# A change to a kernel

A Trainium2 kernel in Tile. Each change is traced through the code before it is run; then its result is given, and at the end why.

## The inputs

From the reference program:

~~~python
D_MODEL = 1024
BATCH = 1
SEQ = 512
DEPTH = 2
HEAD_DIM = 64
A_Q_HEADS = 8
A_KV_HEADS = 2
A_GROUP = A_Q_HEADS // A_KV_HEADS
WINDOW = 128
BLOCK = 128
ROPE_THETA = 500000.0
ROPE_DIM = HEAD_DIM // 4
A_WIDTH = A_Q_HEADS * HEAD_DIM
KV_WIDTH = A_KV_HEADS * HEAD_DIM
B_GROUPS = 8
B_GROUP_DIM = 64
B_WIDTH = B_GROUPS * B_GROUP_DIM
CHUNK = 128
EVEN_IN_WIDTH = A_WIDTH + 2 * KV_WIDTH + 2 * B_WIDTH
EVEN_MIX_WIDTH = A_WIDTH + B_WIDTH
POOL_WINDOWS = (2, 4, 8, 16)
POOL_GROUPS = len(POOL_WINDOWS)
POOL_WIDTH = D_MODEL
POOL_GROUP_DIM = POOL_WIDTH // POOL_GROUPS
MEM_LEN = 256
X_HEADS = 4
X_HEAD_DIM = D_MODEL // X_HEADS
N_EXPERTS = 16
N_EXPERT_GROUPS = 4
EXPERTS_PER_GROUP = N_EXPERTS // N_EXPERT_GROUPS
TOP_K = 2
D_EXPERT = D_MODEL // 2
ALPHA = (2.0 * DEPTH) ** 0.25
BETA = (8.0 * DEPTH) ** -0.25
LN_EPS = 1e-5
kernel_name = "hybrid_swa_sgu_pool_memxattn_groupmoe"
~~~

The reference program's inputs, by name, type and shape:

~~~text
x: float32 [1, 512, 1024]
mem: float32 [1, 256, 1024]
positions: int32 [1, 512]
router_w: float32 [1024, 16]
router_bias: float32 [16]
l0_w_in: float32 [1024, 1792]
l0_sinks: float32 [8]
l0_sgu_ln_g: float32 [512]
l0_sgu_ln_b: float32 [512]
l0_sgu_w: float32 [8, 128, 128]
l0_sgu_b: float32 [8, 128]
l0_w_out: float32 [1024, 1024]
l0_ln1_g: float32 [1024]
l0_ln1_b: float32 [1024]
l0_xq: float32 [1024, 1024]
l0_xkv: float32 [1024, 2048]
l0_xo: float32 [1024, 1024]
l0_ln2_g: float32 [1024]
l0_ln2_b: float32 [1024]
l0_e_gate: float32 [16, 1024, 512]
l0_e_up: float32 [16, 1024, 512]
l0_e_down: float32 [16, 512, 1024]
l0_ln3_g: float32 [1024]
l0_ln3_b: float32 [1024]
l1_w_in: float32 [1024, 1024]
l1_pool_w: float32 [4, 256, 256]
l1_pool_scale: float32 [1024]
l1_w_out: float32 [1024, 1024]
l1_ln1_g: float32 [1024]
l1_ln1_b: float32 [1024]
l1_xq: float32 [1024, 1024]
l1_xkv: float32 [1024, 2048]
l1_xo: float32 [1024, 1024]
l1_ln2_g: float32 [1024]
l1_ln2_b: float32 [1024]
l1_e_gate: float32 [16, 1024, 512]
l1_e_up: float32 [16, 1024, 512]
l1_e_down: float32 [16, 512, 1024]
l1_ln3_g: float32 [1024]
l1_ln3_b: float32 [1024]
~~~

## The kernel

This version passes the check below.

~~~python
import math
from contextlib import ExitStack
import concourse.bass as bass
import concourse.tile as tile
from concourse import mybir
from concourse._compat import with_exitstack
from concourse.bass import ds
from concourse.masks import make_identity
F32 = mybir.dt.float32
F32R = mybir.dt.float32r
BF = mybir.dt.bfloat16
I32 = mybir.dt.int32
AF = mybir.ActivationFunctionType
ALU = mybir.AluOpType
AX = mybir.AxisListType
PSUM = bass.MemoryType.PSUM
DRAM = bass.MemoryType.DRAM
D = 1024
KC = D // 128
SEQ = 512
NT = SEQ // 128
MEM = 256
NE = 16
DE = 512
ALPHA = 4.0 ** 0.25
EPS = 1e-5
NEG = -1.0e30
LOW = -3.0e38
SKIP = 8192
UNITS = 42
MM_BANKS = 4
MOE_DEPTH = 14
INV_FREQ = [1.0, 0.1939227432012558, 0.03760603070259094, 0.007292664609849453,
            0.0014142135623842478, 0.00027424818236552154, 5.3182957344688475e-05,
            1.0313385246263351e-05]
def two_pi_parts():
    parts, rest = [], 2.0 * math.pi
    for _ in range(3):
        m, e = math.frexp(rest)
        p = math.ldexp(math.floor(m * 256.0), e - 8)
        parts.append(p)
        rest -= p
    return parts + [rest]
def dram_rows(ap, n):
    return bass.AP(tensor=ap.tensor, offset=ap.offset, ap=[[0, 128], [1, n]])
@with_exitstack
def kernel_body(ctx: ExitStack, tc: tile.TileContext, I, out, stop=None):
    nc = tc.nc
    pool = lambda name, bufs, **kw: ctx.enter_context(tc.tile_pool(name=name, bufs=bufs, **kw))
    consts = pool("consts", 1)
    units = pool("units", UNITS)
    small = pool("small", 2)
    mmp = pool("mm", MM_BANKS, space=PSUM)
    tpp = pool("tp", 8 - MM_BANKS, space=PSUM)
    dram = pool("scratch", 1, space=DRAM)
    act = nc.scalar.activation
    vec = nc.vector
    mm = nc.tensor.matmul
    transpose = nc.tensor.transpose
    def unit(shape, dt=F32, name="u"):
        return units.tile(shape, dt, name=name, tag="u")
    def mmt(name="mm"):
        return mmp.tile([128, 512], F32, name=name, tag="mm")
    def tpt(name="tp"):
        return tpp.tile([128, 4, 128], F32, name=name, tag="tp")
    def sm(shape, dt=F32, name="sm", bufs=None):
        bufs = bufs or (1 if name[:2] in ("r_", "r4", "r1", "o_") else 2)
        return small.tile(shape, dt, name=name, tag=name, bufs=bufs)
    def tok(t):
        return slice(t * 128, (t + 1) * 128)
    class Stream:
        def __init__(self):
            self.specs, self.span, self.raw = [], {}, {}
            self.loaded = self.taken = 0
            self.depth = 8
        def plan(self, key, w):
            k, n = w.shape
            a = 1024 // n
            first = len(self.specs)
            for i in range(0, k // 128, a):
                self.specs.append((w[i * 128:(i + a) * 128].rearrange("(j p) n -> p j n", p=128), a, n))
            self.span[key] = (first, len(self.specs))
        def pump(self, upto):
            while self.loaded < min(upto, len(self.specs)):
                ap, a, n = self.specs[self.loaded]
                raw = unit([128, a, n], name="raw")
                nc.sync.dma_start(raw, ap)
                self.raw[self.loaded] = raw
                self.loaded += 1
        def take(self, key):
            first, end = self.span[key]
            assert first == self.taken, key
            parts = []
            for i in range(first, end):
                self.pump(i + 1 + self.depth)
                raw = self.raw.pop(i)
                _, a, n = self.specs[i]
                hi = unit([128, a, n], F32R, name="whi")
                act(hi, raw, AF.Copy)
                lo = unit([128, a, n], F32R, name="wlo")
                vec.tensor_sub(lo, raw, hi.bitcast(F32))
                parts += [(hi[:, j], lo[:, j]) for j in range(a)]
            self.taken = end
            return parts
    W = Stream()
    halves = lambda key, w, c0=0: [W.plan((key, n), w[:, c0 + n * 512:c0 + (n + 1) * 512]) for n in range(2)]
    def plan():
        w_in = I["l0_w_in"]
        W.plan("q", w_in[:, 0:512])
        W.plan("kv", w_in[:, 512:768])
        W.plan("bv", w_in[:, 1280:1792])
        W.plan("bu", w_in[:, 768:1280])
        halves("l0_k", I["l0_xkv"])
        for p in ("l0_", "l1_"):
            if p == "l1_":
                halves("l1_v", I["l1_xkv"], D)
                W.plan(("w_in", 1), I["l1_w_in"][:, 512:])
                W.plan(("w_in", 0), I["l1_w_in"][:, :512])
                W.plan("pool_w", I["l1_pool_w"].rearrange("g c d -> (g c) d"))
            halves(p + "w_out", I[p + "w_out"])
            if p == "l0_":
                W.plan(("l0_v", 0), I["l0_xkv"][:, D:D + 512])
            halves(p + "xq", I[p + "xq"])
            if p == "l0_":
                W.plan(("l0_v", 1), I["l0_xkv"][:, D + 512:])
            halves(p + "xo", I[p + "xo"])
            if p == "l0_":
                halves("l1_k", I["l1_xkv"])
            wg, wu, wd = I[p + "e_gate"], I[p + "e_up"], I[p + "e_down"]
            W.plan((p, "g", 0), wg[0])
            W.plan((p, "u", 0), wu[0])
            for e in range(NE):
                if e + 1 < NE:
                    W.plan((p, "g", e + 1), wg[e + 1])
                W.plan((p, "d", e), wd[e])
                if e + 1 < NE:
                    W.plan((p, "u", e + 1), wu[e + 1])
    plan()
    ident = consts.tile([128, 128], F32, name="ident")
    make_identity(nc, ident)
    X = []
    for t in range(NT):
        x = consts.tile([128, D], F32, name=f"x{t}")
        nc.sync.dma_start(x, I["x"][0, tok(t)])
        X.append(x)
    W.pump(4)
    half_neg = consts.tile([128, 16], F32, name="half_neg")
    vec.memset(half_neg, -0.5)
    class Split:
        def __init__(self, n=SEQ, name="xT"):
            self.per = 1024 // n
            self.h = [unit([128, self.per, n], F32R, name + "h") for _ in range(KC // self.per)]
            self.l = [unit([128, self.per, n], F32R, name + "l") for _ in range(KC // self.per)]
        def hi(self, k, s=slice(None)):
            return self.h[k // self.per][:, k % self.per, s]
        def lo(self, k, s=slice(None)):
            return self.l[k // self.per][:, k % self.per, s]
    def split_to(hi, lo, src):
        act(hi, src, AF.Copy)
        vec.tensor_sub(lo, src, hi.bitcast(F32))
    def transpose_split(rows, dst, t, chunks=range(KC)):
        s = tok(t)
        step = min(dst.per, 4)
        for c0 in chunks[::4]:
            tp = tpt()
            for j in range(4):
                transpose(tp[:, j], rows(c0 + j), ident)
            for j in range(0, 4, step):
                i, o = (c0 + j) // dst.per, (c0 + j) % dst.per
                split_to(dst.h[i][:, o:o + step, s], dst.l[i][:, o:o + step, s], tp[:, j:j + step])
    def x_rows(t):
        return lambda c: X[t][:, c * 128:(c + 1) * 128]
    def mm3(ps, sh, sl, mh, ml, first, last):
        mm(ps, sh, mh, start=first, stop=False)
        mm(ps, sh, ml, start=False, stop=False)
        mm(ps, sl, mh, start=False, stop=last)
    def rows_together(xT, w, n, evac):
        acc = [mmt() for _ in range(NT)]
        for k in range(KC):
            h, l = w[k]
            for t in range(NT):
                mm3(acc[t][:, :n], xT.hi(k, tok(t)), xT.lo(k, tok(t)), h, l, k == 0, k == KC - 1)
        for t in range(NT):
            evac(t, acc[t][:, :n])
    def rows_of_tile(xT, w, n, t):
        ps = mmt()[:, :n]
        for k in range(KC):
            h, l = w[k]
            mm3(ps, xT.hi(k, tok(t)), xT.lo(k, tok(t)), h, l, k == 0, k == KC - 1)
        return ps
    def cols(xT, w, evac, order=range(KC)):
        acc = [mmt() for _ in range(4)]
        for i, k in enumerate(order):
            h, l = w[k]
            for m in range(4):
                s = tok(m)
                mm3(acc[m], h[:, s], l[:, s], xT.hi(k), xT.lo(k), i == 0, i == KC - 1)
        for m in range(4):
            evac(m, acc[m])
    class Norm:
        def __init__(self, g, b):
            self.g = unit([128, D], name="ln_g")
            nc.gpsimd.dma_start(self.g, dram_rows(g, D))
            self.b = unit([128, D], name="ln_b")
            nc.gpsimd.dma_start(self.b, dram_rows(b, D))
            self.st = {}
        def stats(self, t, n):
            if t not in self.st:
                self.st[t] = sm([128, 2, 6], name="ln_st", bufs=5)
            vec.bn_stats(self.st[t][:, n], X[t][:, n * 512:(n + 1) * 512])
        def residual(self, t, n, ps):
            xs = X[t][:, n * 512:(n + 1) * 512]
            vec.scalar_tensor_tensor(xs, xs, ALPHA, ps, op0=ALU.mult, op1=ALU.add)
            self.stats(t, n)
        def norm(self, t):
            x = X[t]
            mv = sm([128, 2], name="ln_mv", bufs=4)
            vec.bn_aggr(mv, self.st[t])
            rs = sm([128, 2], name="ln_rs", bufs=4)
            vec.tensor_scalar_add(rs[:, 0:1], mv[:, 1:2], EPS)
            nc.gpsimd.tensor_tensor(rs[:, 1:2], rs[:, 0:1], half_neg[:, 0:1], op=ALU.pow)
            vec.scalar_tensor_tensor(x, x, mv[:, 0:1], self.g, op0=ALU.subtract, op1=ALU.mult)
            vec.scalar_tensor_tensor(x, x, rs[:, 1:2], self.b, op0=ALU.mult, op1=ALU.add)
    def project_and_norm(xT, key, ln, then):
        rows_together(xT, W.take((key, 0)), 512, lambda t, ps: ln.residual(t, 0, ps))
        w = W.take((key, 1))
        for t in range(NT):
            ln.residual(t, 1, rows_of_tile(xT, w, 512, t))
            ln.norm(t)
            then(t)
    def mem_split():
        mT = Split(MEM, "memT")
        for t in range(2):
            rows = unit([128, D], name="mem")
            nc.gpsimd.dma_start(rows, I["mem"][0, tok(t)])
            transpose_split(lambda c: rows[:, c * 128:(c + 1) * 128], mT, t)
        return mT
    def mem_keys(key, mT, kT):
        for n in range(2):
            w = W.take((key, n))
            for m in range(4):
                ps = mmt()[:, :MEM]
                s = tok(m)
                for k in range(KC):
                    h, l = w[k]
                    mm3(ps, h[:, s], l[:, s], mT.hi(k), mT.lo(k), k == 0, k == KC - 1)
                act(kT[n][:, m], ps, AF.Copy)
                yield
    def mem_values(key, mT, v):
        for n in range(2):
            w = W.take((key, n))
            for t in range(2):
                act(v[t][:, n * 512:(n + 1) * 512], rows_of_tile(mT, w, 512, t), AF.Copy)
                yield
    def steps(gen, n):
        for _ in range(n):
            next(gen, None)
    def rope_tables():
        pos_i = sm([128, NT], I32, name="pos_i", bufs=1)
        nc.gpsimd.dma_start(pos_i, I["positions"][0].rearrange("(t p) -> p t", p=128))
        pos = sm([128, NT], name="pos", bufs=1)
        vec.tensor_copy(pos, pos_i)
        inv = sm([128, 8], name="inv", bufs=1)
        for j, f in enumerate(INV_FREQ):
            nc.gpsimd.memset(inv[:, j:j + 1], f)
        ang = sm([128, NT, 8], name="ang", bufs=1)
        vec.tensor_tensor(ang, pos[:, :, None].to_broadcast([128, NT, 8]),
                          inv[:, None, :].to_broadcast([128, NT, 8]), op=ALU.mult)
        magic = 12582912.0
        cs = []
        for name, quarter in (("cos", 0.25), ("sin", 0.0)):
            n = sm([128, NT, 8], name="turns")
            vec.tensor_scalar(n, ang, 1.0 / (2.0 * math.pi), quarter, op0=ALU.mult, op1=ALU.add)
            vec.tensor_scalar_add(n, n, magic)
            vec.tensor_scalar_add(n, n, -magic)
            r = sm([128, NT, 8], name="angle")
            src = ang
            for p in two_pi_parts():
                vec.scalar_tensor_tensor(r, n, -p, src, op0=ALU.mult, op1=ALU.add)
                src = r
            if quarter:
                vec.tensor_scalar_add(r, r, math.pi / 2.0)
            vec.tensor_scalar(r, r, 3.1415925, -3.1415925, op0=ALU.min, op1=ALU.max)
            o = consts.tile([128, NT, 2, 8], F32, name=name)
            for i in range(2):
                act(o[:, :, i], r, AF.Sin)
            cs.append(o)
        return cs
    def even_mixer(xT):
        qr = [unit([128, 2, 512], name="q") for _ in range(2)]
        kv = unit([128, NT, 256], name="kv")
        rows_together(xT, W.take("q"), 512, lambda t, ps: act(qr[t // 2][:, t % 2], ps, AF.Copy))
        cos, sin = rope_tables()
        w = W.take("kv")
        for t in range(NT):
            act(kv[:, t], rows_of_tile(xT, w, 256, t), AF.Copy)
        sk8 = consts.tile([128, 8], F32, name="sinks8")
        nc.gpsimd.dma_start(sk8, dram_rows(I["l0_sinks"], 8))
        sk = consts.tile([128, 2, 4], F32, name="sinks")
        vec.tensor_copy(sk.rearrange("p g (a c) -> p g a c", a=2), sk8.rearrange("p (g c a) -> p g a c", g=2, c=2))
        mask = consts.tile([128, 256], F32, name="band")
        nc.gpsimd.memset(mask, 0.0)
        nc.gpsimd.affine_select(mask[:, :128], mask[:, :128], pattern=[[1, 128]], base=0, channel_multiplier=-1,
                                compare_op=ALU.is_gt, fill=NEG)
        nc.gpsimd.affine_select(mask[:, 128:], mask[:, 128:], pattern=[[-1, 128]], base=0, channel_multiplier=1,
                                compare_op=ALU.is_ge, fill=NEG)
        qT = [unit([128, 2, SEQ], name="qT") for _ in range(2)]
        kT = unit([128, 2, SEQ], name="kTd")
        bv = [unit([128, 2, 512], name="bv") for _ in range(2)]
        bu = [unit([128, 2, 512], name="bu") for _ in range(2)]
        mixA = [unit([128, 2, 512], name="mixA") for _ in range(2)]
        def rotate(t):
            hq = qr[t // 2][:, t % 2].rearrange("p (h d) -> p h d", d=64)
            hk = kv[:, t, 0:128].rearrange("p (h d) -> p h d", d=64)
            rc, rs = (sm([128, 10, 16], name="rope_" + i, bufs=1) for i in "cs")
            for h, a, b in ((hq, 0, 8), (hk, 8, 10)):
                bc = lambda x: x[:, t].rearrange("p a b -> p (a b)")[:, None, :].to_broadcast([128, b - a, 16])
                vec.tensor_tensor(rc[:, a:b], h[:, :, 0:16], bc(cos), op=ALU.mult)
                vec.tensor_tensor(rs[:, a:b], h[:, :, 0:16], bc(sin), op=ALU.mult)
                vec.tensor_tensor(h[:, :, 0:8], rc[:, a:b, 0:8], rs[:, a:b, 8:16], op=ALU.subtract)
                vec.tensor_tensor(h[:, :, 8:16], rc[:, a:b, 8:16], rs[:, a:b, 0:8], op=ALU.add)
            kd = sm([128, 2, 2, 64], name="kd")
            for i in range(2):
                vec.tensor_copy(kd[:, :, i], hk)
            tp = tpt()
            for c in range(4):
                transpose(tp[:, c], qr[t // 2][:, t % 2, c * 128:(c + 1) * 128], ident)
            for g in range(2):
                act(qT[g][:, :, tok(t)], tp[:, 2 * g:2 * g + 2], AF.Copy)
            tp = tpt()
            for g in range(2):
                transpose(tp[:, g], kd[:, g].rearrange("p a b -> p (a b)"), ident)
            act(kT[:, :, tok(t)], tp[:, 0:2], AF.Copy)
        def scores(b, g):
            s = tok(b)
            nk = 256 if b else 128
            ks = slice((b + 1) * 128 - nk, (b + 1) * 128)
            S = unit([128, 4, 256], name="S")
            for a in range(2):
                p3 = mmt().rearrange("p (c k) -> p c k", c=2)
                pr = slice(a * 64, (a + 1) * 64)
                for c in range(2):
                    mm(p3[:, c, :nk], qT[g][pr, c, s], kT[pr, g, ks], start=True, stop=True)
                vec.scalar_tensor_tensor(
                    S[:, 2 * a:2 * a + 2, :nk], p3[:, :, :nk], 0.125,
                    mask[:, None, 256 - nk:].to_broadcast([128, 2, nk]), op0=ALU.mult, op1=ALU.add)
            m = sm([128, 4], name="at_m")
            vec.tensor_reduce(m, S[:, :, :nk], axis=AX.X, op=ALU.max)
            vec.tensor_tensor(m, m, sk[:, g], op=ALU.max)
            nm = sm([128, 2, 4], name="at_nm")
            vec.tensor_scalar_mul(nm[:, 0], m, -1.0)
            vec.tensor_tensor(nm[:, 1], sk[:, g], m, op=ALU.subtract)
            den = sm([128, 3, 4], name="at_den")
            act(den[:, 1], nm[:, 1], AF.Exp)
            for i in range(4):
                act(S[:, i, :nk], S[:, i, :nk], AF.Exp, bias=nm[:, 0, i:i + 1], accum_out=den[:, 0, i:i + 1])
            vec.tensor_tensor(den[:, 2], den[:, 0], den[:, 1], op=ALU.add)
            vec.reciprocal(den[:, 2], den[:, 2])
            return b, g, S, den
        def values(b, g, S, den):
            blocks = [b - 1, b] if b else [b]
            nb = len(blocks)
            PT = unit([128, 4, 2, 128], name="PT")
            for h2 in range(2):
                tp = tpt()
                for i in range(2):
                    for kb in range(nb):
                        transpose(tp[:, 2 * i + kb], S[:, 2 * h2 + i, kb * 128:(kb + 1) * 128], ident)
                src = tp.rearrange("p (i k) q -> p i k q", i=2)[:, :, :nb]
                if h2:
                    vec.tensor_copy(PT[:, 2 * h2:2 * h2 + 2, :nb], src)
                else:
                    act(PT[:, 2 * h2:2 * h2 + 2, :nb], src, AF.Copy)
            pv = tpt("pv").rearrange("p a b -> p (a b)")
            for i in range(4):
                for j, kb in enumerate(blocks):
                    mm(pv[:, i * 64:(i + 1) * 64], PT[:, i, j], kv[:, kb, 128 + g * 64:192 + g * 64],
                       start=j == 0, stop=j == nb - 1)
            vec.tensor_tensor(
                mixA[b // 2][:, b % 2, g * 256:(g + 1) * 256].rearrange("p (c a d) -> p a c d", a=2, c=2),
                pv[:, 0:256].rearrange("p (a c d) -> p a c d", a=2, c=2),
                den[:, 2].rearrange("p (a c) -> p a c", a=2)[:, :, :, None].to_broadcast([128, 2, 2, 64]),
                op=ALU.mult)
        def dense():
            for key, dst in (("bv", bv), ("bu", bu)):
                w = W.take(key)
                for t in range(NT):
                    act(dst[t // 2][:, t % 2], rows_of_tile(xT, w, 512, t), AF.Gelu_apprx_tanh)
                    yield
        fill = dense()
        pend = None
        rotate(0)
        for b in range(NT):
            if b + 1 < NT:
                rotate(b + 1)
            for g in range(2):
                s = scores(b, g)
                steps(fill, 1)
                if pend:
                    values(*pend)
                pend = s
        gbt = unit([128, 2, 512], name="sgu_gb")
        nc.gpsimd.dma_start(gbt[:, 0], dram_rows(I["l0_sgu_ln_g"], 512))
        nc.gpsimd.dma_start(gbt[:, 1], dram_rows(I["l0_sgu_ln_b"], 512))
        bs = consts.tile([128, 8], F32, name="sgu_b")
        nc.gpsimd.dma_start(bs, I["l0_sgu_b"].rearrange("g t -> t g"))
        ws = unit([128, 8, 128], name="sgu_w")
        nc.gpsimd.dma_start(ws, I["l0_sgu_w"].rearrange("g t s -> t g s"))
        nc.gpsimd.affine_select(ws, ws, pattern=[[0, 8], [-1, 128]], base=0, channel_multiplier=1,
                                compare_op=ALU.is_ge, fill=0.0)
        values(*pend)
        wsT = unit([128, 8, 128], name="sgu_wT")
        for q in range(2):
            tp = tpt()
            for j in range(4):
                transpose(tp[:, j], ws[:, 4 * q + j], ident)
            act(wsT[:, 4 * q:4 * q + 4], tp, AF.Copy)
        memT = mem_split()
        mem_kT = [unit([128, 4, MEM], name="mkT") for _ in range(2)]
        fill = mem_keys("l0_k", memT, mem_kT)
        mT = Split(name="mixT")
        def gate(t):
            v2, u2 = bv[t // 2][:, t % 2], bu[t // 2][:, t % 2]
            v3 = v2.rearrange("p (g c) -> p g c", g=8)
            st = sm([128, 8, 6], name="sgu_st")
            mv = sm([128, 8, 2], name="sgu_mv")
            for g in range(8):
                vec.bn_stats(st[:, g], v3[:, g])
                vec.bn_aggr(mv[:, g], st[:, g])
            rs = sm([128, 2, 8], name="sgu_rs")
            vec.tensor_scalar_add(rs[:, 0], mv[:, :, 1], EPS)
            nc.gpsimd.tensor_tensor(rs[:, 1], rs[:, 0], half_neg[:, :8], op=ALU.pow)
            bc = lambda a: a[:, :, None].to_broadcast([128, 8, 64])
            vec.tensor_tensor(v3, v3, bc(mv[:, :, 0]), op=ALU.subtract)
            vec.tensor_tensor(v3, v3, bc(rs[:, 1]), op=ALU.mult)
            vec.tensor_tensor(v2, v2, gbt[:, 0], op=ALU.mult)
            vec.tensor_tensor(v2, v2, gbt[:, 1], op=ALU.add)
            ps = mmt()
            for g in range(8):
                mm(ps[:, g * 64:(g + 1) * 64], wsT[:, g], v3[:, g], start=True, stop=True)
            vec.tensor_tensor(v3, ps.rearrange("p (g c) -> p g c", g=8), bc(bs), op=ALU.add)
            vec.tensor_tensor(u2, u2, v2, op=ALU.mult)
        for t in range(NT):
            gate(t)
            transpose_split(lambda c: mixA[t // 2][:, t % 2, c * 128:(c + 1) * 128], mT, t, range(4))
            steps(fill, 2)
            transpose_split(lambda c: bu[t // 2][:, t % 2, (c - 4) * 128:(c - 3) * 128], mT, t, range(4, 8))
        steps(fill, 9)
        return mT, memT, mem_kT
    def odd_mixer(xT):
        inv = consts.tile([128, 16], F32, name="inv_count")
        for j in range(16):
            nc.gpsimd.memset(inv[:, j:j + 1], 1.0 / (j + 1))
        psc = consts.tile([128, KC], F32, name="pool_scale")
        nc.gpsimd.dma_start(psc, I["l1_pool_scale"].rearrange("(c p) -> p c", p=128))
        pT = Split(name="poolT")
        def pooled(g, h):
            win = 2 << g
            src, sh = h, 1
            while sh < win:
                d = unit([128, 2, SEQ], name="sums")
                vec.tensor_copy(d[:, :, :sh], src[:, :, :sh])
                vec.tensor_tensor(d[:, :, sh:], src[:, :, sh:], src[:, :, :SEQ - sh], op=ALU.add)
                src, sh = d, 2 * sh
            edge = src[:, :, :win - 1]
            vec.tensor_tensor(edge, edge, inv[:, None, :win - 1].to_broadcast([128, 2, win - 1]), op=ALU.mult)
            vec.tensor_tensor(edge, edge, h[:, :, :win - 1], op=ALU.subtract)
            rest = src[:, :, win - 1:]
            vec.scalar_tensor_tensor(rest, rest, 1.0 / win, h[:, :, win - 1:], op0=ALU.mult, op1=ALU.subtract)
            split_to(pT.h[g], pT.l[g], src)
        hT = {g: unit([128, 2, SEQ], name="hT") for g in (2, 3, 0, 1)}
        for n in (1, 0):
            cols(xT, W.take(("w_in", n)),
                 lambda m, ps: act(hT[2 * n + m // 2][:, m % 2], ps, AF.Copy))
            for g in (2 * n + 1, 2 * n):
                pooled(g, hT[g])
        w = W.take("pool_w")
        mT = Split(name="mapT")
        for g in (3, 2, 1, 0):
            for m in range(2):
                ps = mmt()
                for k in range(2):
                    h, l = w[2 * g + k]
                    mm3(ps, h[:, tok(m)], l[:, tok(m)], pT.hi(2 * g + k), pT.lo(2 * g + k), k == 0, k == 1)
                c = 2 * g + m
                act(mT.hi(c), ps, AF.Copy, scale=psc[:, c:c + 1])
                vec.scalar_tensor_tensor(mT.lo(c), ps, psc[:, c:c + 1], mT.hi(c).bitcast(F32),
                                         op0=ALU.mult, op1=ALU.subtract)
        return mT
    def cross_attention(xT, key, kT, v, fill):
        qT = [unit([128, 2, SEQ], name="xqT") for _ in range(4)]
        for n in range(2):
            cols(xT, W.take((key, n)), lambda m, ps: act(qT[2 * n + m // 2][:, m % 2], ps, AF.Copy))
        PT = [unit([128, 2, SEQ], name="xPT") for _ in range(4)]
        def scores(t):
            S = unit([128, 4, MEM], name="xS")
            m = sm([128, 4], name="x_m")
            nm = sm([128, 4], name="x_nm")
            den = sm([128, 2, 4], name="x_den")
            for hp in range(2):
                ps = mmt().rearrange("p (h k) -> p h k", h=2)
                for i in range(2):
                    h = 2 * hp + i
                    for j in range(2):
                        c = 2 * h + j
                        mm(ps[:, i], qT[h][:, j, tok(t)], kT[c // 4][:, c % 4], start=j == 0, stop=j == 1)
                hs = slice(2 * hp, 2 * hp + 2)
                vec.tensor_reduce(m[:, hs], ps, axis=AX.X, op=ALU.max)
                vec.tensor_scalar_mul(nm[:, hs], m[:, hs], -0.0625)
                for i in range(2):
                    h = 2 * hp + i
                    act(S[:, h], ps[:, i], AF.Exp, bias=nm[:, h:h + 1], scale=0.0625, accum_out=den[:, 0, h:h + 1])
                vec.reciprocal(den[:, 1, hs], den[:, 0, hs])
                for i in range(2):
                    h = 2 * hp + i
                    vec.tensor_scalar_mul(S[:, h], S[:, h], den[:, 1, h:h + 1])
            return S
        def turn(t, S):
            for hp in range(2):
                tp = tpt()
                for i in range(2):
                    for k in range(2):
                        transpose(tp[:, 2 * i + k], S[:, 2 * hp + i, k * 128:(k + 1) * 128], ident)
                for i in range(2):
                    (vec.tensor_copy if i else nc.scalar.copy)(PT[2 * hp + i][:, :, tok(t)], tp[:, 2 * i:2 * i + 2])
        prev = None
        for t in range(NT):
            S = scores(t)
            if prev is not None:
                turn(t - 1, prev)
            prev = S
        turn(NT - 1, prev)
        steps(fill, 9)
        oT = Split(name="oT")
        for h in range(4):
            for j in range(2):
                c = 2 * h + j
                ps = mmt()
                for k in range(2):
                    mm(ps, v[k][:, c * 128:(c + 1) * 128], PT[h][:, k], start=k == 0, stop=k == 1)
                split_to(oT.hi(c), oT.lo(c), ps)
        return oT
    class Tables:
        def __init__(self):
            self.w = consts.tile([128, KC, NE], F32, name="router_w")
            nc.gpsimd.dma_start(self.w, I["router_w"].rearrange("(k p) e -> p k e", p=128))
            self.b = consts.tile([128, NE], F32, name="router_b")
            nc.gpsimd.dma_start(self.b, dram_rows(I["router_bias"], NE))
            small_ints = dict(allow_small_or_imprecise_dtypes=True)
            self.slot = consts.tile([128, 128], F32, name="slot")
            nc.gpsimd.iota(self.slot, pattern=[[1, 128]], base=1, channel_multiplier=0, **small_ints)
            self.desc = consts.tile([128, NE], F32, name="desc")
            nc.gpsimd.iota(self.desc, pattern=[[-1, NE]], base=NE, channel_multiplier=0, **small_ints)
            self.ones = consts.tile([128, 128], BF, name="ones_b")
            nc.gpsimd.memset(self.ones, 1.0)
            self.upto = consts.tile([128, 128], BF, name="upto")
            nc.gpsimd.affine_select(self.upto, self.ones, pattern=[[1, 128]], base=0, channel_multiplier=-1,
                                    compare_op=ALU.is_ge, fill=0.0)
            self.tok = consts.tile([128, NT, NE, 5], BF, name="tokv")
            f = consts.tile([128, 2, NT], F32, name="tokf")
            nc.gpsimd.iota(f[:, 0], pattern=[[0, NT]], base=0, channel_multiplier=1, **small_ints)
            nc.gpsimd.iota(f[:, 1], pattern=[[128, NT]], base=-SKIP, channel_multiplier=0, **small_ints)
            for i in range(2):
                vec.tensor_copy(self.tok[:, :, :, i], f[:, i, :, None].to_broadcast([128, NT, NE]))
            self.xg = []
            for i in range(2):
                xg = consts.tile([128, D], F32, name=f"xg{i}")
                nc.gpsimd.memset(xg, 0.0)
                self.xg.append(xg)
    class Router:
        def __init__(self, p, tb):
            self.p, self.tb = p, tb
            self.x_dram = dram.tile([SEQ, D], F32, name=p + "x")
            self.y_dram = dram.tile([SEQ, D], F32, name=p + "y")
            self.lg = sm([128, NT, NE], name="r_lg")
            self.idx = sm([128, NE], I32, name="r_idx")
            self.ws = sm([128, NE], name="r_ws")
        def tile_in(self, t):
            nc.scalar.dma_start(self.x_dram[tok(t)], X[t])
            xa = unit([128, D], name="xa")
            act(xa, X[t], AF.Copy, scale=ALPHA)
            nc.scalar.dma_start(self.y_dram[tok(t)], xa)
            xT = unit([128, KC, 128], name="rxT")
            for q in range(2):
                tp = tpt()
                for j in range(4):
                    transpose(tp[:, j], X[t][:, (4 * q + j) * 128:(4 * q + j + 1) * 128], ident)
                act(xT[:, 4 * q:4 * q + 4], tp, AF.Copy)
            ps = tpt("lg")[:, 0, :NE]
            for k in range(KC):
                mm(ps, xT[:, k], self.tb.w[:, k], start=k == 0, stop=k == KC - 1)
            vec.tensor_copy(self.lg[:, t], ps)
        def route(self):
            tb = self.tb
            T3 = [128, NT, NE]
            lg = self.lg
            b4 = lambda a: a[:, :, None].to_broadcast(T3)
            tt, red = vec.tensor_tensor, vec.tensor_reduce
            w4 = lambda n: sm([128, NT], name="r4_" + n)
            w16 = lambda n: sm(T3, name="r16_" + n)
            mx = w4("mx")
            red(mx, lg, axis=AX.X, op=ALU.max)
            tt(lg, lg, b4(mx), op=ALU.subtract)
            sc = w16("sc")
            act(sc, lg, AF.Exp)
            total = w4("sum")
            red(total, sc, axis=AX.X, op=ALU.add)
            vec.reciprocal(total, total)
            tt(sc, sc, b4(total), op=ALU.mult)
            bi = w16("bi")
            tt(bi, sc, tb.b[:, None, :].to_broadcast(T3), op=ALU.add)
            bi4 = bi.rearrange("p t (g e) -> p t g e", e=4)
            v = [bi4[:, :, :, i] for i in range(4)]
            q = sm([128, 8, NT, 4], name="r_q")
            tt(q[:, 0], v[0], v[1], op=ALU.max)
            tt(q[:, 1], v[0], v[1], op=ALU.min)
            tt(q[:, 2], v[2], v[3], op=ALU.max)
            tt(q[:, 3], v[2], v[3], op=ALU.min)
            tt(q[:, 4], q[:, 0], q[:, 2], op=ALU.max)
            tt(q[:, 5], q[:, 0], q[:, 2], op=ALU.min)
            tt(q[:, 6], q[:, 1], q[:, 3], op=ALU.max)
            tt(q[:, 5], q[:, 5], q[:, 6], op=ALU.max)
            gs = q[:, 7]
            tt(gs, q[:, 4], q[:, 5], op=ALU.add)
            def first_max(dst, src, n, tag):
                m = w4("m" + tag)
                bc = lambda a: a[:, :, None].to_broadcast([128, NT, n])
                red(m, src, axis=AX.X, op=ALU.max)
                tt(dst, src, bc(m), op=ALU.is_equal)
                tt(dst, dst, tb.desc[:, None, :n].to_broadcast([128, NT, n]), op=ALU.mult)
                red(m, dst, axis=AX.X, op=ALU.max)
                tt(dst, dst, bc(m), op=ALU.is_equal)
            gsel = sm([128, NT, 4], name="r_gsel")
            first_max(gsel, gs, 4, "g")
            rest = sm([128, NT, 4], name="r_rest")
            vec.tensor_scalar(rest, gsel, -LOW, LOW, op0=ALU.mult, op1=ALU.add)
            mb = w16("mb")
            mb4 = mb.rearrange("p t (g e) -> p t g e", e=4)
            b44 = lambda a: a[:, :, :, None].to_broadcast([128, NT, 4, 4])
            tt(mb4, bi4, b44(gsel), op=ALU.mult)
            tt(mb4, mb4, b44(rest), op=ALU.add)
            s1, mk = w16("s1"), w16("mk")
            first_max(s1, mb, NE, "a")
            vec.scalar_tensor_tensor(mb, s1, LOW, mb, op0=ALU.mult, op1=ALU.add)
            first_max(mk, mb, NE, "b")
            tt(mk, mk, s1, op=ALU.add)
            mkb = sm(T3, BF, name="r_mkb")
            vec.tensor_copy(mkb, mk)
            cnt = tpt("cnt")
            for t in range(NT):
                o = cnt[:, 0, t * NE:(t + 1) * NE]
                for u in range(t):
                    mm(o, tb.ones, mkb[:, u], start=u == 0, stop=False)
                mm(o, tb.upto, mkb[:, t], start=t == 0, stop=True)
            tot = cnt[:, 1, :NE]
            for t in range(NT):
                mm(tot, tb.ones, mkb[:, t], start=t == 0, stop=t == NT - 1)
            wt = w16("wt")
            tt(wt, sc, mk, op=ALU.mult)
            den = w4("den")
            red(den, wt, axis=AX.X, op=ALU.add)
            vec.reciprocal(den, den)
            tt(wt, wt, b4(den), op=ALU.mult)
            for i in range(3):
                vec.tensor_copy(tb.tok[:, :, :, 2 + i], wt)
                if i < 2:
                    tt(wt, wt, tb.tok[:, :, :, 2 + i], op=ALU.subtract)
            self.pos = sm(T3, name="r_pos")
            tt(self.pos, cnt[:, 0, :NT * NE].rearrange("p (t e) -> p t e", e=NE), mk, op=ALU.mult)
            most = sm([128, 1], name="r_most")
            red(most, tot, axis=AX.X, op=ALU.max)
            self.most = sm([128, 1], I32, name="r_mosti")
            vec.tensor_copy(self.most, most)
        def one_hot(self, pos):
            oh = sm([128, NT, 128], BF, name="r_oh", bufs=2)
            vec.tensor_tensor(oh, self.tb.slot[:, None, :].to_broadcast([128, NT, 128]),
                              pos.to_broadcast([128, NT, 128]), op=ALU.is_equal)
            return oh
        def rows_of(self, idx, ws, ps):
            row = sm([128, NE], name="r_row")[:, :idx.shape[1]]
            vec.tensor_reduce(row, ps[:, :, 0:2], axis=AX.X, op=ALU.add)
            vec.tensor_scalar_add(idx, row, float(SKIP))
            vec.tensor_reduce(ws, ps[:, :, 2:5], axis=AX.X, op=ALU.add)
        def index(self, es):
            n = len(es)
            ps = tpt("idx").rearrange("p a b -> p (a b)")[:, :8 * n].rearrange("p (e c) -> p e c", c=8)
            for i, e in enumerate(es):
                oh = self.one_hot(self.pos[:, :, e:e + 1])
                for t in range(NT):
                    mm(ps[:, i, :5], oh[:, t], self.tb.tok[:, t, e], start=t == 0, stop=t == NT - 1)
            s = slice(es[0], es[0] + n)
            self.rows_of(self.idx[:, s], self.ws[:, s], ps)
        def fetch(self, xg, idx):
            nc.gpsimd.indirect_dma_start(
                out=xg, out_offset=None, in_=self.x_dram[:],
                in_offset=bass.IndirectOffsetOnAxis(ap=idx, axis=0), bounds_check=SEQ - 1, oob_is_err=False)
        def store(self, ye, idx):
            nc.gpsimd.indirect_dma_start(
                out=self.y_dram[:], out_offset=bass.IndirectOffsetOnAxis(ap=idx, axis=0),
                in_=ye, in_offset=None, bounds_check=SEQ - 1, oob_is_err=False, compute_op=ALU.add)
    def expert_rows(w, xT):
        ps = mmt()
        for k in range(KC):
            mm3(ps, xT.hi(k), xT.lo(k), *w[k], k == 0, k == KC - 1)
        return ps
    def moe(r, before_gate):
        p, tb = r.p, r.tb
        groups = {0: [0], 1: [1], 2: [2, 3], 4: [4, 5, 6, 7], 8: list(range(8, 16))}
        def fetch(e):
            if e < NE:
                r.fetch(tb.xg[e % 2], r.idx[:, e:e + 1])
        def turned(e):
            xT = Split(128, "xgT")
            transpose_split(lambda c: tb.xg[e % 2][:, c * 128:(c + 1) * 128], xT, 0)
            return xT
        def hidden(g_ps, u_ps):
            h = unit([128, DE], name="h")
            act(h, g_ps, AF.Silu)
            vec.tensor_tensor(h, h, u_ps, op=ALU.mult)
            return h
        r.index(groups[0])
        fetch(0)
        r.index(groups[1])
        fetch(1)
        xT = turned(0)
        before_gate()
        g_ps = expert_rows(W.take((p, "g", 0)), xT)
        u_ps = expert_rows(W.take((p, "u", 0)), xT)
        for e in range(NE):
            h = hidden(g_ps, u_ps)
            if e + 2 in groups:
                r.index(groups[e + 2])
            if e + 1 < NE:
                nxt = turned(e + 1)
                fetch(e + 2)
                g_ps = expert_rows(W.take((p, "g", e + 1)), nxt)
            hT = unit([128, 2, 4, 128], F32R, name="hT")
            tp = tpt()
            for j in range(4):
                transpose(tp[:, j], h[:, j * 128:(j + 1) * 128], ident)
            split_to(hT[:, 0], hT[:, 1], tp)
            w = W.take((p, "d", e))
            ye = unit([128, D], name="ye")
            acc = [mmt() for _ in range(2)]
            for k in range(4):
                for n in range(2):
                    s = slice(n * 512, (n + 1) * 512)
                    mm3(acc[n], hT[:, 0, k], hT[:, 1, k], w[k][0][:, s], w[k][1][:, s], k == 0, k == 3)
            for n in range(2):
                act(ye[:, n * 512:(n + 1) * 512], acc[n], AF.Copy, scale=r.ws[:, e:e + 1])
            r.store(ye, r.idx[:, e:e + 1])
            if e + 1 < NE:
                u_ps = expert_rows(W.take((p, "u", e + 1)), nxt)
    def overflow(r):
        p, tb = r.p, r.tb
        wg, wu, wd = I[p + "e_gate"], I[p + "e_up"], I[p + "e_down"]
        most = nc.values_load(r.most[0:1, 0:1], min_val=0, max_val=SEQ)
        with tc.If(most > 128):
            with tc.For_i(0, NE, 1) as e:
                for blk in range(1, NT):
                    pos = sm([128, NT], name="o_pos")
                    vec.tensor_scalar_add(pos, r.pos[:, :, ds(e, 1)].rearrange("p t e -> p (t e)"), -128.0 * blk)
                    oh = r.one_hot(pos[:, :, None])
                    tv = sm([128, NT, 5], BF, name="o_tv")
                    vec.tensor_copy(tv, tb.tok[:, :, ds(e, 1)].rearrange("p t e c -> p t (e c)"))
                    ps = tpt("idx")[:, 0, :5]
                    for t in range(NT):
                        mm(ps, oh[:, t], tv[:, t], start=t == 0, stop=t == NT - 1)
                    idx = sm([128, 1], I32, name="o_idx")
                    ws = sm([128, 1], name="o_ws")
                    r.rows_of(idx, ws, ps[:, None, :])
                    xg = tb.xg[0]
                    r.fetch(xg, idx)
                    xT = unit([128, KC, 128], name="rxT")
                    for q in range(2):
                        tp = tpt()
                        for j in range(4):
                            transpose(tp[:, j], xg[:, (4 * q + j) * 128:(4 * q + j + 1) * 128], ident)
                        act(xT[:, 4 * q:4 * q + 4], tp, AF.Copy)
                    acc = []
                    for w in (wg, wu):
                        ps = mmt()
                        for i in range(4):
                            raw = unit([128, 2, 512], name="raw")
                            nc.sync.dma_start(raw, w[ds(e, 1), i * 256:(i + 1) * 256].rearrange(
                                "e (j p) n -> p (e j) n", p=128))
                            for j in range(2):
                                k = 2 * i + j
                                mm(ps, xT[:, k], raw[:, j], start=k == 0, stop=k == KC - 1)
                        acc.append(ps)
                    h = unit([128, DE], name="h")
                    act(h, acc[0], AF.Silu)
                    vec.tensor_tensor(h, h, acc[1], op=ALU.mult)
                    hT = unit([128, 4, 128], name="hT")
                    tp = tpt()
                    for j in range(4):
                        transpose(tp[:, j], h[:, j * 128:(j + 1) * 128], ident)
                    act(hT, tp, AF.Copy)
                    ye = unit([128, D], name="ye")
                    acc = [mmt() for _ in range(2)]
                    for k in range(4):
                        raw = unit([128, D], name="raw")
                        nc.sync.dma_start(raw, wd[ds(e, 1), k * 128:(k + 1) * 128].rearrange("e p n -> p (e n)"))
                        for n in range(2):
                            mm(acc[n], hT[:, k], raw[:, n * 512:(n + 1) * 512], start=k == 0, stop=k == 3)
                    for n in range(2):
                        act(ye[:, n * 512:(n + 1) * 512], acc[n], AF.Copy, scale=ws)
                    r.store(ye, idx)
    def combine(r, ln, then):
        for t in range(NT):
            nc.scalar.dma_start(X[t], r.y_dram[tok(t)])
        for t in range(NT):
            for n in range(2):
                ln.stats(t, n)
            ln.norm(t)
            then(t)
    def finish():
        for t in range(NT):
            nc.sync.dma_start(out[0, tok(t)], X[t])
    def norm(p, i):
        return Norm(I[f"{p}ln{i}_g"], I[f"{p}ln{i}_b"])
    xT = Split()
    for t in range(NT):
        transpose_split(x_rows(t), xT, t)
    tb = None
    for layer in range(2):
        p = f"l{layer}_"
        if layer == 0:
            mT, memT, kT = even_mixer(xT)
            v = [unit([128, D], name="v") for _ in range(2)]
            vfill = mem_values("l0_v", memT, v)
        else:
            mT = odd_mixer(xT)
        ln = norm(p, 1)
        x1T = Split(name="x1T")
        project_and_norm(mT, p + "w_out", ln, lambda t: transpose_split(x_rows(t), x1T, t))
        if stop == p + "ln1":
            return finish()
        if layer == 0:
            steps(vfill, 2)
        oT = cross_attention(x1T, p + "xq", kT, v, vfill)
        ln = norm(p, 2)
        if layer == 0:
            tb = Tables()
        r = Router(p, tb)
        project_and_norm(oT, p + "xo", ln, r.tile_in)
        if stop == p + "ln2":
            return finish()
        W.depth = MOE_DEPTH
        r.route()
        if layer == 0:
            kT = [unit([128, 4, MEM], name="mkT") for _ in range(2)]
            kfill = mem_keys("l1_k", memT, kT)
            moe(r, lambda: steps(kfill, 9))
            v = [unit([128, D], name="v") for _ in range(2)]
            vfill = mem_values("l1_v", memT, v)
        else:
            moe(r, lambda: None)
        W.depth = 8
        ln = norm(p, 3)
        if layer == 0:
            steps(vfill, 2)
            pass
            xT = Split()
            def then(t):
                transpose_split(x_rows(t), xT, t)
            combine(r, ln, then)
            if stop == p + "ln3":
                return finish()
            steps(vfill, 9)
        else:
            pass
            combine(r, ln, lambda t: nc.sync.dma_start(out[0, tok(t)], X[t]))
_INS = ["x", "mem", "positions", "router_w", "router_bias",
        "l0_w_in", "l0_sinks", "l0_sgu_ln_g", "l0_sgu_ln_b", "l0_sgu_w", "l0_sgu_b", "l0_w_out",
        "l0_ln1_g", "l0_ln1_b", "l0_xq", "l0_xkv", "l0_xo", "l0_ln2_g", "l0_ln2_b",
        "l0_e_gate", "l0_e_up", "l0_e_down", "l0_ln3_g", "l0_ln3_b",
        "l1_w_in", "l1_pool_w", "l1_pool_scale", "l1_w_out",
        "l1_ln1_g", "l1_ln1_b", "l1_xq", "l1_xkv", "l1_xo", "l1_ln2_g", "l1_ln2_b",
        "l1_e_gate", "l1_e_up", "l1_e_down", "l1_ln3_g", "l1_ln3_b"]
_OUTS = [((1, 512, 1024), 'float32')]
def kernel(**inputs):
    import numpy as _np
    import concourse.bacc as _bacc
    import concourse.tile as _tile
    from concourse import mybir as _mybir
    from concourse.bass_utils import run_bass_kernel_spmd as _run
    nc = _bacc.Bacc("TRN2", target_bir_lowering=False, num_devices=1)
    arrays, args = {}, {}
    for name in _INS:
        a = _np.ascontiguousarray(inputs[name])
        arrays[f"in_{name}_dram"] = a
        args[name] = nc.dram_tensor(f"in_{name}_dram", a.shape, _mybir.dt.from_np(a.dtype), kind="ExternalInput").ap()
    outs = []
    for i, (shape, dtype) in enumerate(_OUTS):
        dt = _mybir.dt.from_np(_np.dtype(dtype))
        outs.append(nc.dram_tensor(f"out_{i}_dram", shape, dt, kind="ExternalOutput").ap())
    with _tile.TileContext(nc) as tc:
        kernel_body(tc, args, outs[0])
    r = _run(nc, [arrays], core_ids=[0])
    got = tuple(r.results[0][f"out_{i}_dram"] for i in range(len(_OUTS)))
    return got[0]
~~~

## The check

Each version is built for the chip and then run in the instruction-level simulator with its race detector on. The run must end, and the outputs must be finite and agree with the reference within bounds. A version can fail by a data race, a semaphore race, a deadlock, NaN or inf, wrong values, a read of memory that it has not written, or a refusal by the build. The simulator fills memory that was never written with NaN and refuses most reads of bytes that still belong to an earlier tile. Tile gives a tile its slot at its first write; tiles of one tag take their slots in the order in which the code first writes them, while other ready work may be reordered; a deadlock over slots is found when the kernel is built.

## Change 1, to the kernel above

~~~diff
--- before.py
+++ after.py
@@ -756,11 +756,10 @@
         wg, wu, wd = I[p + "e_gate"], I[p + "e_up"], I[p + "e_down"]
         most = nc.values_load(r.most[0:1, 0:1], min_val=0, max_val=SEQ)
         with tc.If(most > 128):
-            with tc.For_i(0, NE, 1) as e:
-                for blk in range(1, NT):
-                    pos = sm([128, NT], name="o_pos")
-                    vec.tensor_scalar_add(pos, r.pos[:, :, ds(e, 1)].rearrange("p t e -> p (t e)"), -128.0 * blk)
-                    oh = r.one_hot(pos[:, :, None])
+            for _ in range(1, NT):
+                vec.tensor_scalar_add(r.pos, r.pos, -128.0)
+                with tc.For_i(0, NE, 1) as e:
+                    oh = r.one_hot(r.pos[:, :, ds(e, 1)])
                     tv = sm([128, NT, 5], BF, name="o_tv")
                     vec.tensor_copy(tv, tb.tok[:, :, ds(e, 1)].rearrange("p t e c -> p t (e c)"))
                     ps = tpt("idx")[:, 0, :5]
@@ -860,7 +859,7 @@
         ln = norm(p, 3)
         if layer == 0:
             steps(vfill, 2)
-            pass
+            overflow(r)
             xT = Split()
             def then(t):
                 transpose_split(x_rows(t), xT, t)
@@ -869,7 +868,7 @@
                 return finish()
             steps(vfill, 9)
         else:
-            pass
+            overflow(r)
             combine(r, ln, lambda t: nc.sync.dma_start(out[0, tok(t)], X[t]))
 _INS = ["x", "mem", "positions", "router_w", "router_bias",
         "l0_w_in", "l0_sinks", "l0_sgu_ln_g", "l0_sgu_ln_b", "l0_sgu_w", "l0_sgu_b", "l0_w_out",
~~~

### Trace

1. The diff, hunk by hunk.
   - Hunk 1, in `overflow`: the loop nest is inverted. The loop over blocks becomes the outer Python loop `for _ in range(1, NT)`, and `tc.For_i(0, NE, 1)` is inside it. The tile `o_pos` is gone. `r.pos` ([128, 4, 16] F32, tag `r_pos`, one slot) is decremented in place, and `r.pos[:, :, ds(e, 1)]` goes straight to `one_hot`.
   - Hunk 2, layer 0: `pass` becomes `overflow(r)` after `steps(vfill, 2)`. This makes `overflow` live. It touches, among others, tags `u`, `mm`, `tp`, `r_oh`, `r_row`, `o_tv`, `o_idx`, `o_ws`, the constant `tb.xg[0]`, and the DRAM tiles `x_dram` and `y_dram`.
   - Hunk 3, layer 1: the same call before `combine`.

2. The block arithmetic. `route` makes `self.pos` as `cnt * mk`: a selected token holds its 1-based rank within the expert, any other holds 0. `index` matches it against `slot`, which is 1..128.
   - First trip: `vec.tensor_scalar_add(r.pos, r.pos, -128.0)` gives rank 129 → 1, rank 256 → 128, rank 128 → 0, unselected → -128.
   - Second trip: rank 257 → 1, unselected → -256.
   - Third trip: rank 385 → 1, rank 512 → 128, unselected → -384.

   Every value is a small integer, exact in FP32. The old form subtracted 128·blk from an untouched `r.pos`; the running form gives the same numbers. The subtraction stands outside the `For_i`, so it happens once per block and not once per expert.

3. Does anything need the old `r.pos` afterwards? Its readers are `index` and `overflow`. The last `index` in `moe` is at e = 6, for experts 8 to 15, ahead of the call. Layer 1 builds a new `Router` whose `route` writes all of `r_pos` with `tt(self.pos, ...)`. The damaged values are never read again.

4. Are the in-place write and the loop reads ordered? Block 2's decrement writes what block 1's `one_hot` reads at a register-held column. Tile tracks the tile's accesses, and the default loop edge is a drain with all-engine barriers. Both instructions are on VectorE; Tile orders them from the dependency. No manual semaphore is involved.

5. The new operand: `r.pos[:, :, ds(e, 1)]` has shape [128, 4, 1], with steps 16 and 1. `one_hot` does `pos.to_broadcast([128, NT, 128])`, the same shape that `index` passes as `self.pos[:, :, e:e + 1]`. Only the start is in a register, e·4 bytes, with e from 0 to 15. At e = 15 the reach is element 3·16 + 15 = 63 of 64, inside the row. Partitions come from dim 0. Both SBUF inputs span 128 partitions, so they start in one quadrant. Legal.

6. The body's first run as live code. `tv` is [128, 4, 5] BF copied from `tb.tok`, whose columns 0, 1 were written in `Tables` and 2..4 in `route`. `ps = tpt("idx")[:, 0, :5]` gets four matmuls with start at t = 0. `ps[:, None, :]` is [128, 1, 5]; `rows_of` reduces columns 0:2 to `row[:, :1]` and 2:5 to `ws`. A filled slot gives p + 128t - 8192 + 8192, its token. An empty slot gives 8192, over the bound 511, and weight 0.

7. Could an empty slot bring NaN? The fetch skips that row, so `xg` keeps older bytes. `tb.xg[0]` was memset to 0 and then only received `x_dram` rows, all finite. Its store is skipped too. That closes it.

8. Repeated destinations in one scatter: a token has one rank in an expert, so it appears in at most one slot per block. Across blocks and experts the accumulating DMAs touch the same `y_dram`. They must not overlap, by the Trainium skill's DMA page; Tile sees the DRAM tile written by each, and each loop iteration ends in a barrier. `combine` reads `y_dram` afterwards as an ordinary dependency.

9. PSUM slots in one iteration. Tag `mm`: two for gate and up, then two for `acc`, four banks, all evacuated by `act` or `tensor_tensor`. Tag `tp`: idx, two for `xT`, one for `hT`, each evacuated. Accumulation groups are each in their own tile. `h` has one PSUM input and one SBUF input. No bank holds two open groups.

10. Slots of tag `u` around the call in layer 0. `steps(vfill, 2)` finishes both rows of n = 0, so its split weights are dead.
   - Live: `v` 2, `kT` 2, `memT` 4, `ln` 2. Raw tiles ahead are about 8 and no more than 14 by the depths used.
   - That is at most 24 of 42. The loop holds `rxT`, eight raw tiles for gate and up, `h`, `hT`, `ye` and four raw tiles for down, 16 in all even if none were reused. 24 + 16 = 40.

   The raw tiles were first written before the `If`, and nothing in the block waits for a tile that is released only after it. Layer 1 holds fewer. No slot cycle.

11. Shapes of the weight loads. `w[ds(e, 1), i*256:(i+1)*256]` is [1, 256, 512], rearranged to [128, 2, 512], matching `raw`. `wd[ds(e, 1), k*128:...]` gives [128, 1024]. The matmuls are FP32 on both sides with N = 512, one bank.

12. SBUF space, with rows rounded up to 32 bytes.
   - `units`: 42 × 4096 = 172032.
   - `consts`: 29216, led by X 16384 and `xg` 8192.
   - `small` before: rope and attention tags 4320, SGU 640, norm 576, cross attention 192, router tags with `r_oh` 2048 and `r_row` 64 another 5312, total 11040.
   - Sum 212288. New: `o_tv` 64, `o_idx` 32, `o_ws` 32, so 212416.

   The limit is about 208 KiB, about 212,800, leaving about 400 bytes. It fits, tightly.

13. The branch itself: `values_load` reads `r.most`, an I32 written by `route` from `tot`, whose maximum is at most 512. All partitions hold the same total. If no expert exceeds 128 the body is skipped, and results equal those of the passing kernel; if one does, the added rows are the proper overflow contributions. Either way the values move toward the reference. Layer 0's `most` slot is rewritten only in layer 1's `route`.

14. Weighing. No certain fault was found. The riskiest new access is the in-place decrement of `r.pos` against the register-indexed reads in the loops, closed by Tile's dependency on `r.pos` and the barrier on each loop edge. The thinnest margins are the about 400 bytes of SBUF and the first build of the dynamic block. The forecast is a pass.

Verdict before the run: it passes the check (chance of passing: 77 in 100).

### Result

The version deadlocked.

~~~text
DeadlockException: Deadlock detected!
Tile rxT_6723 (needed by I-6691, BassTileConditionalBlock from kernel.py::758) is waiting for a slot of tag 'u' of pool 'units' (bufs=42); only 20 of that tag's slots are held (by ln_b_6607, ln_g_6605, memTh_1218, memTh_1219, memTl_1220, memTl_1221, mkT_3268, mkT_3269, raw_6443, raw_6449, raw_6487, raw_6493, raw_6499, raw_6505, raw_6547, raw_6553, raw_6559, raw_6565, v_6603, v_6604), but this control-flow block can't start until as many are free as its body uses.
If the tiles on a line above must be live at the same time, raise bufs= for their tag or give some of them another tag.
  line 897, in kernel: with _tile.TileContext(nc) as tc:
~~~

## Trying a fix

The message says that the `If` block cannot start: 20 slots of tag `u` are held, 22 of 42 are free, and the body needs more. The held ones are `ln` 2, `memT` 4, `mkT` 2, `v` 2 and 10 `raw`: 14 loads ahead after `moe`, less the 4 taken by `steps(vfill, 2)`. Their remaining uses come after the block. One `For_i` body makes 16 `u` tiles (`rxT`, 8 `raw`, `h`, `hT`, `ye`, 4 `raw`), but the Python loop writes that body three times inside the `If`: 48 tiles, so likely all 42 slots are claimed. Step 10 counted one copy. The line that set it off is the live `overflow(r)` in layer 0. A repair has to bring the three copies together to at most 22 tiles. Twelve of each 16 are `raw`, so two reused `raw` buffers per body suffice; about 400 spare bytes allow no new slot.

~~~diff
--- before.py
+++ after.py
@@ -778,8 +778,9 @@
                         act(xT[:, 4 * q:4 * q + 4], tp, AF.Copy)
                     acc = []
+                    raws = [unit([128, 2, 512], name="raw") for _ in range(2)]
                     for w in (wg, wu):
                         ps = mmt()
                         for i in range(4):
-                            raw = unit([128, 2, 512], name="raw")
+                            raw = raws[i % 2]
                             nc.sync.dma_start(raw, w[ds(e, 1), i * 256:(i + 1) * 256].rearrange(
                                 "e (j p) n -> p (e j) n", p=128))
@@ -799,8 +800,9 @@
                     acc = [mmt() for _ in range(2)]
                     for k in range(4):
-                        raw = unit([128, D], name="raw")
-                        nc.sync.dma_start(raw, wd[ds(e, 1), k * 128:(k + 1) * 128].rearrange("e p n -> p (e n)"))
+                        raw = raws[k % 2]
+                        nc.sync.dma_start(raw.rearrange("p j n -> p (j n)"),
+                                          wd[ds(e, 1), k * 128:(k + 1) * 128].rearrange("e p n -> p (e n)"))
                         for n in range(2):
-                            mm(acc[n], hT[:, k], raw[:, n * 512:(n + 1) * 512], start=k == 0, stop=k == 3)
+                            mm(acc[n], hT[:, k], raw[:, n], start=k == 0, stop=k == 3)
                     for n in range(2):
                         act(ye[:, n * 512:(n + 1) * 512], acc[n], AF.Copy, scale=ws)
~~~

Each body now makes six `u` tiles: `rxT`, two `raw`, `h`, `hT` and `ye`. Three copies make 18, under the 22 free slots even if none is reused, and layer 1 holds fewer. Each reload of a `raw` buffer waits for the matmuls that read it, a dependency Tile tracks. No SBUF is added. The remaining risk is a fault in the dynamic block that the deadlock hid, such as a similar claim on tag `mm` or `tp`; their earlier tiles can all be evacuated first. Chance of passing: 77 in 100.

The patched version passed the check.

The run confirms that two shared `raw` buffers per body let the block start, and that the rest passes the check; it was not run on a chip. It does not show how the body's slots are counted, nor that a repair had to bring the three copies to at most 22 tiles: the same block writes twelve tiles each of `mm` and `tp`, which have four slots each, and it starts. Nor does it show whether any expert had more than 128 tokens, so that the body ran. The patch cures the shortage and keeps the inverted nest and both calls. It gives up loading more than two weight pieces ahead within a trip. The layer 1 call runs the same `overflow`, so it has the same patch.

## Why change 1 failed

The deciding rule is the message's: the `If` starts only when as many slots are free as its body uses. The failing version could not start with 22 free, though one copy of the expert body makes 16 tiles, so more than one copy is counted; whether all three count in full is not shown. Before the change `overflow` was never called, so no such block stood in the program.

On a chip. The build stops while the instructions are being ordered, so no program exists and nothing reaches a chip.

The trace in hindsight. Step 10 went wrong. It wrote "16 in all even if none were reused. 24 + 16 = 40", counting one copy of the body, although step 1 had called the outer loop a Python loop, which emits a copy per trip.

It also closed on "nothing in the block waits for a tile that is released only after it", taking slots to be handed out one by one inside the block. The `If` is scheduled as one discrete unit, so the block itself waits for such tiles.

"Layer 1 holds fewer" is true, but the "No slot cycle" drawn from it rests on the same count of one copy (layer 1 alone was not run).

The bound of 24 held was sound. Step 14 named the `r.pos` decrement, SBUF space and the first build of the dynamic block as the risks. The patched version keeps the first two and passed; the third is where the build stopped, but the step gave no slot count for it.

To carry over. When a change puts a Python loop inside a `tc.If`, multiply the body's tiles per tag by the loop's trips and compare that with the slots left by tiles that must outlive the block. A total that fits is safe without any reuse. A larger total is a warning and not a proof of deadlock, as `mm` and `tp` show with twelve tiles each on four slots; it is a risk where tiles that outlive the block hold slots of the tag.
